# A change to a kernel

A Trainium2 kernel in raw Bass. Each change is traced through the code before it is run; then its result is given, and at the end why.

## The inputs

From the reference program:

~~~python
D_MODEL = 1024
BATCH = 1
SEQ = 256
DEPTH = 2
CHUNK = 64
EPS = 1e-6
PLE_DIM = 256
BRANCH_W = 512
N_BRANCH = 3
GLA_HEADS = 4
GLA_DK = 64
GLA_DV = 128
GLA_RANK = 16
GLA_TAU = 16.0
SB_HEADS = 8
SB_HD = 64
SB_QBLOCK = 128
SWA_QHEADS = 8
SWA_KVHEADS = 2
SWA_GROUP = SWA_QHEADS // SWA_KVHEADS
SWA_HD = 64
SWA_WINDOW = 128
SWA_NCHUNKS = SWA_WINDOW // CHUNK
REL_BUCKETS = 32
REL_MAX_DIST = 128
D_FF = 4 * D_MODEL
IN_SPLITS = (
    GLA_HEADS * GLA_DK,
    GLA_HEADS * GLA_DK,
    GLA_HEADS * GLA_DV,
    GLA_HEADS * GLA_DV,
    GLA_RANK,
    SB_HEADS * SB_HD,
    SB_HEADS * SB_HD,
    SB_HEADS * SB_HD,
    SWA_QHEADS * SWA_HD,
    SWA_KVHEADS * SWA_HD,
    SWA_KVHEADS * SWA_HD,
    N_BRANCH * D_MODEL,
)
IN_WIDTH = sum(IN_SPLITS)
kernel_name = "hybrid_gla_stickbreak_swa_block"
_drawn_inputs = setup_inputs
def setup_inputs(seed: int = 0) -> dict:
    key = jax.random.key(seed)
    ks = jax.random.split(key, 18)
    f32 = jnp.float32
    def nrm(k, shape, scale):
        return jax.random.normal(k, shape, f32) * scale
    return {
        "x": nrm(ks[0], (BATCH, SEQ, D_MODEL), 1.0),
        "p": nrm(ks[1], (DEPTH, BATCH, SEQ, PLE_DIM), 1.0),
        "norm_mix": 1.0 + nrm(ks[2], (DEPTH, D_MODEL), 0.05),
        "w_in": nrm(ks[3], (DEPTH, D_MODEL, IN_WIDTH), D_MODEL ** -0.5),
        "w_a2": nrm(ks[4], (DEPTH, GLA_RANK, GLA_HEADS * GLA_DK), GLA_RANK ** -0.5),
        "b_a": nrm(ks[5], (DEPTH, GLA_HEADS * GLA_DK), 0.1),
        "gla_norm": 1.0 + nrm(ks[6], (DEPTH, GLA_HEADS * GLA_DV), 0.05),
        "sinks": nrm(ks[7], (DEPTH, SWA_QHEADS), 1.0),
        "rel_bias": nrm(ks[8], (REL_BUCKETS, SWA_QHEADS), 0.5),
        "w_branch": nrm(ks[9], (DEPTH, N_BRANCH, BRANCH_W, D_MODEL), BRANCH_W ** -0.5),
        "w_out": nrm(ks[10], (DEPTH, D_MODEL, D_MODEL), D_MODEL ** -0.5),
        "norm_mlp": 1.0 + nrm(ks[11], (DEPTH, D_MODEL), 0.05),
        "w_up": nrm(ks[12], (DEPTH, D_MODEL, D_FF), D_MODEL ** -0.5),
        "w_down": nrm(ks[13], (DEPTH, D_FF, D_MODEL), D_FF ** -0.5),
        "norm_ple": 1.0 + nrm(ks[14], (DEPTH, D_MODEL), 0.05),
        "w_ple": nrm(ks[15], (DEPTH, PLE_DIM, D_MODEL), PLE_DIM ** -0.5),
        "w_ple_gate": nrm(ks[16], (DEPTH, D_MODEL, D_MODEL), D_MODEL ** -0.5),
        "norm_final": 1.0 + nrm(ks[17], (D_MODEL,), 0.05),
    }
def setup_inputs(seed=0):
    import zlib
    import numpy as np
    out = dict(_drawn_inputs(seed))
    spreads = {}
    factors = {'b_a': 3.446, 'gla_norm': 2.852, 'sinks': 8.0, 'norm_ple': 6.916}
    for name, (base, spread) in spreads.items():
        noise = np.random.default_rng([zlib.crc32(name.encode()), seed]).standard_normal(out[name].shape)
        drawn = base * np.exp(spread * noise) if base else spread * noise
        out[name] = __import__('jax').numpy.asarray(drawn.astype(out[name].dtype))
    for name, factor in factors.items():
        out[name] = (out[name] * factor).astype(out[name].dtype)
    return out
~~~

## The kernel

This version passes the check below. Parts that the changes do not touch are left out, as marked.

~~~python
import math
from contextlib import ExitStack
import numpy as np
import concourse.bass as bass
from concourse import mybir
F32 = mybir.dt.float32
F32R = mybir.dt.float32r
I32 = mybir.dt.int32
ALU = mybir.AluOpType
ACT = mybir.ActivationFunctionType
AX = mybir.AxisListType
P = 128
D, S, DEPTH = 1024, 256, 2
DT = D // P
RB = S // P
CHUNK, NC = 64, S // 64
EPS = 1e-6
PLE = 256
BW = 512
BT = BW // P
FF = 4 * D
FT = FF // P
REL_BUCKETS, REL_MAX = 32, 128
SPLITS = dict(qa=256, ka=256, va=512, ra=512, alr=16, qb=512, kb=512, vb=512, qc=512, kc=128, vc=128, gate=3 * D)
# ... lines 25 to 28 left out
IN_WIDTH = _c
RANK = 16
SCALE = 64 ** -0.5
TAU = 16.0
MASKED = -3e38
UNITS = []
UNIT_OF = {}
def _add(name, *units):
    UNIT_OF[name] = len(UNITS)
    UNITS.extend(units)
def _cols(matrix, sub, kt, first, width, step):
    return [(matrix, sub, 0, kt, c, step) for c in range(first, first + width, step)]
# ... lines 41 to 53 left out
U = len(UNITS)
KIND = [max((n for n in UNIT_OF if UNIT_OF[n] <= u), key=lambda n: UNIT_OF[n]) for u in range(U)]
WITHIN = [u - UNIT_OF[KIND[u]] for u in range(U)]
DOWN_K = FT // DT
ROW_MAJOR = ("va", "vb")
BY_VECTOR = ("qa", "ka", "branch0", "branch1", "branch2", "out", "up", "down", "pleg")
GROUPS = []
# ... lines 61 to 71 left out
G = len(GROUPS)
ENDS = [1 + KIND[u].startswith("branch") + 3 * (KIND[u] == "ple") for u in range(U)]
DONE = [sum(ENDS[:u + 1]) for u in range(U)]
GROUPS_OF = {u: [g for g in range(G) if GROUPS[g][0] == u] for u in range(U)}
GROUP_DONE = [DONE[GROUPS[g][0]] - (g != GROUPS_OF[GROUPS[g][0]][-1]) for g in range(G)]
ORDINAL = [sum(1 for h in range(g + 1) if GROUPS[h][2] == GROUPS[g][2]) for g in range(G)]
N_FREED = {e: sum(1 for g in GROUPS if g[2] == e) for e in ("scalar", "vector")}
RAW = 3
SPLIT = 3
BANKS = 2
V_BA, V_GLA, V_MLP, V_PLE, V_MIX, V_SINK = 0, 2, 6, 14, 22, 30
NV = 38
TURNED = 30
VECTORS = ((V_BA, 2, "b_a"), (V_GLA, 4, "gla_norm"), (V_MLP, 8, "norm_mlp"), (V_PLE, 8, "norm_ple"), (V_MIX, 8, "norm_mix"))
ROUNDS = 4
TILE = 384
WIN_LOGITS = [10, 13, 17, 21]
WIN_TURN = [12, 15, 19, 23]
WIN_OUT = [13, 16, 20, 24]
STICK_LOGITS = [14, 18, 22, 26]
STICK_BETWEEN = [16, 20, 24, 28]
STICK_OUT = [17, 21, 25, 29]
def t5_bucket(rel):
    half = REL_BUCKETS // 2
    exact = half // 2
    ret = half if rel > 0 else 0
    n = abs(rel)
    if n < exact:
        return ret + n
    large = exact + int(np.float32(np.log(np.float32(n) / np.float32(exact)))
                        / np.float32(math.log(REL_MAX / exact)) * np.float32(half - exact))
    return ret + min(large, half - 1)
WIN = 192
RELS = 320
C_ID, C_TRI, C_SB, C_GLA, C_SCAN = 0, 128, 256, 384, 512
C_KEEP = 768
C_WIN, C_HOT = 768, 768 + WIN
C_ALL = C_HOT + RELS
def constants():
    c = np.zeros((P, C_ALL), np.float32)
    a, b = np.arange(P)[:, None], np.arange(P)[None, :]
# ... lines 113 to 117 left out
    key = np.arange(WIN)[None, :] - CHUNK
# ... lines 119 to 123 left out
class Signal:
    def __init__(self, sem, per_layer):
        self.sem, self.per_layer = sem, per_layer
    def now(self, i, n):
        return i * self.per_layer + (self.per_layer + n)
    def past(self, i, n):
        return i * self.per_layer + n
def build(nc, A, out):
    with ExitStack() as ctx:
        region = None
        def sb(name, shape, dt=F32, where=None):
            return (where or ctx).enter_context(nc.sbuf_tensor(name, shape, dt))
        def sem(name):
            return ctx.enter_context(nc.semaphore(name))
        pair = [ctx.enter_context(nc.psum_tensor(f"pair{j}", [P, 2, 512], F32)) for j in range(4)]
        M = [pair[b // 2][:, b % 2, :] for b in range(6)]
# ... lines 140 to 147 left out
        const = sb("const", [P, C_KEEP])
# ... lines 149 to 153 left out
        sinks = sb("sinks", [P, DEPTH, 8])
# ... lines 155 to 157 left out
        vec = sb("vec", [P, NV])
# ... lines 159 to 170 left out
        ident = const[:, C_ID:C_ID + P]
# ... lines 172 to 176 left out
            rows = sb("rows", [P, RB, D], where=region)
            vec_rows = sb("vec_rows", [DEPTH * TURNED, P], where=region)
            set_c = sb("set_c", [P, WIN + RELS], where=region)
            rel_w = sb("rel_w", [REL_BUCKETS, 8], where=region)
# ... lines 181 to 205 left out
        with ExitStack() as region:
            u_hi = sb("u_hi", [P, FT, S], F32R, where=region)
            u_lo = sb("u_lo", [P, FT, S], F32R, where=region)
            relu = sb("relu", [P, 2, 2 * S], where=region)
            u_sq = sb("u_sq", [P, 2 * S], where=region)
        sq = work[:, 1280:1792].rearrange("p (k s) -> p k s", k=2)
        sq_sum = work[:, 1792:2304].rearrange("p (k s) -> p k s", k=2)
# ... lines 213 to 219 left out
        go = h[:, 0:4, :]
        gc = h[:, 4:8, :]
        sz = work[:, 0:768].rearrange("p (b n) -> p b n", b=2)
        sl = work[:, 768:1536].rearrange("p (b n) -> p b n", b=2)
        sbeta = work[:, 1536:2304].rearrange("p (b n) -> p b n", b=2)
        toep_dram = nc.dram_tensor("toeplitz", (8, RELS), F32, kind="Internal").ap()
        load_x, load_ident, load_vec, load_late, load_fin = (sem("load_" + n) for n in ("x", "ident", "vec", "late", "fin"))
        setup_pe, setup_act, setup_dve, setup_pool = (sem(n) for n in ("setup_pe", "setup_act", "setup_dve", "setup_pool"))
        toep_out, toep_in = sem("toep_out"), sem("toep_in")
        stored = sem("stored")
        waited = sem("waited")
        fin = {n: sem("fin_" + n) for n in ("pe", "act", "dve")}
        n_slot = [sum(1 for u in range(U) if u % RAW == r) for r in range(RAW)]
        landed = [Signal(sem(f"raw_landed{r}"), 16 * n_slot[r]) for r in range(RAW)]
        small_landed = Signal(sem("small_landed"), 16 * (1 + 1))
        p_landed = Signal(sem("p_landed"), 16)
        per = dict(
# ... lines 237 to 239 left out
            mean_done=3, p_turned=1,
            hi_ready=U, freed_scalar=N_FREED["scalar"], squares=12, root_started=6, x_hi_ready=12, h_hi_ready=4,
            gla_act=15, silu_ready=1, win_act=6 * ROUNDS, stick_act=4 * ROUNDS, o_hi_ready0=1, o_hi_ready1=ROUNDS,
            o_hi_ready2=ROUNDS, gate_ready=3, merged_hi=4, u_sq_ready=16, u_hi_ready=16, p_hi_ready=1, ple_ready=4,
# ... lines 244 to 249 left out
        sig = {n: Signal(sem(n), c) for n, c in per.items() if c}
        def freed(e, i, g, last_layer=False):
            s = sig["freed_" + GROUPS[g][2]]
            e.wait_ge(s.sem, s.past(i, ORDINAL[g]) if last_layer else s.now(i, ORDINAL[g]))
        def on(e, name, i, n):
            e.wait_ge(sig[name].sem, sig[name].now(i, n))
        def before(e, name, i, n):
            e.wait_ge(sig[name].sem, sig[name].past(i, n))
        def alone(e):
            e.sem_inc(waited, 1)
        def tick(ins, name):
            return ins.then_inc(sig[name].sem, 1)
        block = ctx.enter_context(nc.Block())
        @block.sync
        def _(sp):
            for half in range(2):
                f = slice(half * (D // 2), (half + 1) * (D // 2))
                sp.dma_start(rows[:, :, f], A["x"].rearrange("(b p) d -> p b d", p=P)[:, :, f]).then_inc(load_x, 16)
            with sp.Fori(0, DEPTH) as i:
                before(sp, "decay_done", i, 1)
                alone(sp)
                sp.dma_start(w_alr[:], A["w_in"][i].rearrange("(k p) n -> p k n", p=P)[:, :, AT_COL["alr"]:AT_COL["alr"] + RANK]).then_inc(small_landed.sem, 16)
                sp.dma_start(w_a2[:], A["w_a2"][i]).then_inc(small_landed.sem, 16)
                before(sp, "p_turned", i, 1)
                alone(sp)
                sp.dma_start(p_rows[:], A["p"][i].rearrange("(b q) n -> q b n", q=P)).then_inc(p_landed.sem, 16)
                for u, (name, sub, k0, kt, c0, w) in enumerate(UNITS):
                    if u >= RAW:
                        on(sp, "lo_ready", i, u - RAW + 1)
                    else:
                        before(sp, "lo_ready", i, max(v for v in range(U) if v % RAW == u) + 1)
                    alone(sp)
                    src = A[name][i] if sub is None else A[name][i, sub]
                    src = src.rearrange("(k p) n -> p k n", p=P)[:, k0:k0 + kt, c0:c0 + w]
                    sp.dma_start(raw[u % RAW][:].rearrange("p (k n) -> p k n", k=kt), src).then_inc(landed[u % RAW].sem, 16)
            s = sig["products_done"]
            sp.wait_ge(s.sem, s.past(DEPTH, DONE[UNIT_OF["ple"] - 1]))
            sp.dma_start(fin_g[:], A["norm_final"].unsqueeze(0).broadcast_to([P, D])).then_inc(load_fin, 16)
            for n in range(2 * RB):
                b, half = divmod(n, 2)
                f = slice(half * (D // 2), (half + 1) * (D // 2))
                sp.wait_ge(fin["dve"], 5 + n)
                sp.dma_start(out[b * P:(b + 1) * P, f], rows[:, b, f]).then_inc(stored, 16)
            sp.wait_ge(stored, 16 * 2 * RB)
        @block.tensor
        def _(pe):
            def three(dst, hi, lo, m_hi, m_lo, start, stop):
                nc.tensor.matmul(dst, hi, m_hi, start=start, stop=False, skip_group_check=True)
                nc.tensor.matmul(dst, hi, m_lo, start=False, stop=False, skip_group_check=True)
                return nc.tensor.matmul(dst, lo, m_hi, start=False, stop=stop, skip_group_check=True)
            def mm(dst, lhsT, rhs, start=True, stop=True):
                return nc.tensor.matmul(dst, lhsT, rhs, start=start, stop=stop, skip_group_check=True)
            pe.wait_ge(load_ident, 16)
            pe.wait_ge(load_vec, 16 * len(VECTORS))
            nc.tensor.transpose(M[4][:, 0:DEPTH * TURNED], vec_rows[:], ident[0:DEPTH * TURNED, 0:DEPTH * TURNED]).then_inc(setup_pe, 1)
            pe.wait_ge(load_x, 32)
            for g in range(4):
                for k in range(2):
                    for b in range(RB):
                        last = nc.tensor.transpose(M[g][:, k * S + b * P:k * S + (b + 1) * P], rows[:, b, (2 * g + k) * P:(2 * g + k + 1) * P], ident)
                last.then_inc(setup_pe, 1)
            pe.wait_ge(setup_dve, 1)
            pe.wait_ge(load_late, 16 * 4)
            mm(M[5][0:8, 0:RELS], rel_w[:], set_c[0:REL_BUCKETS, WIN:WIN + RELS]).then_inc(setup_pe, 1)
            with pe.Fori(0, DEPTH) as i:
                def mean_of_squares(n):
                    e = pe
                    if n == 0:
                        before(e, "sq_sum_ready", i, 6)
                        before(e, "squares", i, 12)
                    else:
                        on(e, "sq_sum_ready", i, 2 * n)
                        on(e, "squares", i, 4 * n)
                    for j, t in enumerate((sq_sum[:, 0], sq_sum[:, 1], sq[:, 0], sq[:, 1])):
                        last = mm(M[5][:, 0:S], mean_d[:], t, start=j == 0, stop=j == 3)
                    tick(last, "mean_done")
                def unit(u):
                    kind, n = KIND[u], WITHIN[u]
                    _, _, k0, kt, c0, w = UNITS[u]
                    hi = w_hi[u % SPLIT][:].rearrange("p (k n) -> p k n", k=kt)
# ... lines 330 to 393 left out
                for u in range(U):
# ... lines 395 to 520 left out
                    if u == UNIT_OF["out"]:
                        pe.wait_ge(p_landed.sem, p_landed.now(i, 16))
                        for t in range(PLE // P):
                            for b in range(RB):
# ... lines 525 to 527 left out
            for g in range(4):
                pe.wait_ge(sig["x_ready"].sem, sig["x_ready"].past(DEPTH, g + 1))
                for b in range(RB):
                    for k in range(2):
                        last = nc.tensor.transpose(M[2 * b + g // 2][:, (2 * (g % 2) + k) * P:(2 * (g % 2) + k + 1) * P], x[:, 2 * g + k, b * P:(b + 1) * P], ident)
            last.then_inc(fin["pe"], 1)
            pe.wait_ge(sig["sq_sum_ready"].sem, sig["sq_sum_ready"].past(DEPTH, 6))
            pe.wait_ge(sig["squares"].sem, sig["squares"].past(DEPTH, 12))
            for b in range(RB):
                for j, t in enumerate((sq_sum[:, 0], sq_sum[:, 1], sq[:, 0], sq[:, 1])):
                    last = mm(M[5 - b][:, 0:1], t[:, b * P:(b + 1) * P], mean_d[:, 0:1], start=j == 0, stop=j == 3)
            last.then_inc(fin["pe"], 1)
        def split_of(u):
            return (False, DONE[u - SPLIT]) if u >= SPLIT else (True, DONE[max(v for v in range(U) if v % SPLIT == u)])
        @block.scalar
        def _(act):
            copy = nc.scalar.activation
            act.dma_start(const[:], A["constants"][:, 0:C_KEEP]).then_inc(load_ident, 16)
            for c0, n, name in VECTORS:
                act.dma_start(vec_rows[DEPTH * c0:DEPTH * (c0 + n), :], A[name].rearrange("l (a p) -> (l a) p", p=P)).then_inc(load_vec, 16)
            act.preload_act_table_set("natural_log_exp_and_others")
            act.wait_ge(setup_pe, 1)
            copy(vecs[:, 0:DEPTH * TURNED], M[4][:, 0:DEPTH * TURNED], ACT.Copy).then_inc(setup_act, 1)
            def square(j, last_sum):
                if j >= 2:
                    act.wait_ge(sig["sq_sum_ready"].sem, last_sum)
                tick(copy(sq_sum if j == 0 else sq, x[:, 2 * j:2 * j + 2, :], ACT.Square), "squares")
            def high_of_x(j, m):
                dst, g = ((h_hi, vec[:, V_MLP:V_MLP + DT]), (h_hi, vec[:, V_PLE:V_PLE + DT]), (m_hi, g_next[:]))[m]
                for k in (2 * j, 2 * j + 1):
                    last = copy(dst[:, k, :], x[:, k, :], ACT.Copy, scale=g[:, k:k + 1])
                tick(last, "x_hi_ready")
            for j in range(4):
                act.wait_ge(sig["x_ready"].sem, sig["x_ready"].now(-1, j + 1))
                high_of_x(j, 2)
                square(j, sig["sq_sum_ready"].now(-1, 4 + j - 1))
            act.wait_ge(setup_pe, 1 + 4 + 1)
            copy(toep[:], M[5][0:8, 0:RELS], ACT.Copy).then_inc(setup_act, 1)
            with act.Fori(0, DEPTH) as i:
                def split(u):
                    past, n = split_of(u)
                    s = sig["products_done"]
                    act.wait_ge(s.sem, s.past(i, n) if past else s.now(i, n))
                    r = landed[u % RAW]
                    act.wait_ge(r.sem, r.now(i, 16 * (u // RAW + 1)))
                    tick(copy(w_hi[u % SPLIT][:], raw[u % RAW][:], ACT.Copy), "hi_ready")
                def norm(n):
                    on(act, "var_ready", i, n + 1)
                    tick(copy(n_y[:], n_v[:], ACT.Ln), "root_started")
                    on(act, "root_started", i, 2 * n + 1)
                    tick(copy(n_y[:], n_y[:], ACT.Exp, scale=-0.5), "root_started")
                def high_of_h():
                    for j in range(4):
                        on(act, "h_ready", i, 2 * j + 2)
                        tick(copy(h_hi[:, 2 * j:2 * j + 2, :], h[:, 2 * j:2 * j + 2, :], ACT.Copy), "h_hi_ready")
                def empty_late(g):
                    u, n, engine = GROUPS[g]
                    m = {"out": 0, "down": 1, "pleg": 2}.get(KIND[u])
                    if m is not None:
                        square(n, sig["sq_sum_ready"].now(i, 2 * m + n - 1))
                def empty(g):
                    u, n, engine = GROUPS[g]
                    kind = KIND[u]
                    src = ring[g % BANKS]
                    two = src.rearrange("p (k n) -> p k n", k=2)
                    if engine == "vector":
                        f = sig["freed_vector"]
                        if kind in ("out", "down"):
                            act.wait_ge(f.sem, f.now(i, ORDINAL[g]))
                            high_of_x(n, 0 if kind == "out" else 1)
                        if kind == "branch2":
                            on(act, "merged", i, 5 + n)
                            tick(copy(m_hi[:, 2 * n:2 * n + 2, :], h[:, 2 * n:2 * n + 2, :], ACT.Copy), "merged_hi")
                        if kind == "up":
                            act.wait_ge(f.sem, f.now(i, ORDINAL[g]))
                            if n:
                                on(act, "u_lo_ready", i, n)
                            tick(copy(u_sq[:], relu[:, n % 2, :], ACT.Square), "u_sq_ready")
                            tick(copy(u_hi[:, 2 * n:2 * n + 2, :], relu[:, n % 2, :], ACT.Square), "u_hi_ready")
                        if kind == "pleg":
                            act.wait_ge(f.sem, f.now(i, ORDINAL[g]))
                            buf = q_b[:, 2 * (n % 2):2 * (n % 2) + 2, :]
                            tick(copy(buf, buf, ACT.Sigmoid), "ple_gate_ready")
                            on(act, "x_ready", i, n + 1)
                            high_of_x(n, 2)
                        return
                    on(act, "products_done", i, GROUP_DONE[g])
                    if kind == "kcvc":
                        for kv in range(2):
                            for half in range(2):
                                copy(k_c[64 * half:64 * half + 64, kv, :], src[64 * kv:64 * kv + 64, 0:S], ACT.Copy)
                        last = copy(v_c[:], src[:, S:2 * S].rearrange("p (b n) -> p b n", b=RB), ACT.Copy)
                    else:
                        if kind.startswith("gate"):
                            b = int(kind[-1])
                            if b:
                                on(act, "freed_vector", i, ORDINAL[GROUPS_OF[UNIT_OF[f"branch{b - 1}"] + n // 2][n % 2]])
                            else:
                                on(act, "o_hi_ready0", i, 1)
                        dst = {"qa": lambda: q_a[:], "ka": lambda: k_a[:], "qb": lambda: q_b[:, 2 * n:2 * n + 2, :],
                               "kb": lambda: k_b[:, 2 * n:2 * n + 2, :], "qc": lambda: q_c[:, 2 * n:2 * n + 2, :],
                               "ra": lambda: r_t[:, 2 * n:2 * n + 2, :], "va": lambda: v_a[:, :, 256 * n:256 * n + 256],
                               "vb": lambda: v_b[:, :, 256 * n:256 * n + 256]}.get(kind, lambda: gate[:, 2 * n:2 * n + 2, :])()
                        last = copy(dst, two, ACT.Copy)
                    tick(last, "freed_scalar")
                split(0)
                split(1)
                for u in range(U + 1):
                    if u == 1:
                        norm(0)
                        high_of_h()
                    if u == UNIT_OF["up"] + 1:
                        norm(1)
                    if u == UNIT_OF["pleg"] + 1:
                        norm(2)
                    if u:
                        for g in GROUPS_OF[u - 1]:
                            empty(g)
                    if u + 2 < U and u in WIN_LOGITS:
                        split(u + 2)
                    if u == UNIT_OF["ple"]:
                        for j in range(4):
                            on(act, "products_done", i, DONE[u] - 3 + j)
                            tick(copy(gate[:, 2 * j:2 * j + 2, :], M[j].rearrange("p (k n) -> p k n", k=2), ACT.Copy), "ple_ready")
                    if u == 2:
                        on(act, "decay_done", i, 1)
                        on(act, "vec_ready", i, 1)
                        for t in range(2):
                            tick(copy(ga[:, t, :], M[1][:, t * S:(t + 1) * S], ACT.Identity, bias=vec[:, V_BA + t:V_BA + t + 1]), "gla_act")
                        on(act, "gla_dve", i, 1)
                        tick(copy(gb, gb, ACT.Exp), "gla_act")
# ... lines 659 to 705 left out
                    if u in STICK_OUT:
                        t = STICK_OUT.index(u)
                        on(act, "stick_out_done", i, t + 1)
                        tick(copy(o_hi[2][:, t, :], M[5][:, 0:S], ACT.Copy), "o_hi_ready2")
                    if u in STICK_LOGITS:
                        t = STICK_LOGITS.index(u)
                        on(act, "stick_logits_done", i, t + 1)
                        if t == 0:
                            on(act, "gla_dve", i, 24)
                        tick(copy(sz, pair[1][:, :, 0:TILE], ACT.Copy, scale=SCALE), "stick_act")
                        on(act, "stick_dve", i, 4 * t + 1)
                        tick(copy(sl, sl, ACT.Exp), "stick_act")
                        on(act, "stick_act", i, 4 * t + 2)
                        tick(copy(sl, sl, ACT.Ln, bias=1.0), "stick_act")
                    if u in STICK_BETWEEN:
                        t = STICK_BETWEEN.index(u)
                        on(act, "stick_dve", i, 4 * t + 4)
                        tick(copy(sl, sbeta, ACT.Exp), "stick_act")
                    if KIND[min(u, U - 1)].startswith("branch") and WITHIN[u] == 0:
                        b = int(KIND[u][-1])
                        on(act, "freed_scalar", i, ORDINAL[GROUPS_OF[u - 1][0]])
                        tick(copy(gate[:], gate[:], ACT.Sigmoid), "gate_ready")
                        act.preload_act_table_set("natural_log_exp_and_others")
                    if u == UNIT_OF["out"]:
                        on(act, "p_turned", i, 1)
                        tick(copy(p_hi[:], M[0].rearrange("p (k n) -> p k n", k=2), ACT.Copy), "p_hi_ready")
                    if u + 2 < U and u not in WIN_LOGITS:
                        split(u + 2)
                    if u:
                        for g in GROUPS_OF[u - 1]:
                            empty_late(g)
                    if u == U:
                        act.preload_act_table_set("natural_log_exp_and_others")
            act.wait_ge(fin["dve"], 1)
            copy(y_row[:, 1, :], y_row[:, 0, :], ACT.Ln).then_inc(fin["act"], 1)
            act.wait_ge(fin["act"], 1)
            copy(y_row[:, 1, :], y_row[:, 1, :], ACT.Exp, scale=-0.5).then_inc(fin["act"], 1)
        @block.vector
        def _(dve):
            tt, ts, stt = nc.vector.tensor_tensor, nc.vector.tensor_scalar, nc.vector.scalar_tensor_tensor
            nc.vector.memset(mean_d[:], 1.0 / D)
            nc.vector.memset(mean_v[:], 1.0 / P)
            nc.vector.memset(ones[:], 1.0).then_inc(setup_dve, 1)
            nc.vector.memset(vecs[:, DEPTH * TURNED:], 1.0)
            def low_of_x(j, m):
                hi, lo, g = ((h_hi, h_lo, vec[:, V_MLP:V_MLP + DT]), (h_hi, h_lo, vec[:, V_PLE:V_PLE + DT]), (m_hi, m_lo, g_next[:]))[m]
                for k in (2 * j, 2 * j + 1):
                    last = stt(lo[:, k, :], x[:, k, :], g[:, k:k + 1], hi[:, k, :].bitcast(F32), ALU.mult, ALU.subtract)
                tick(last, "x_lo_ready")
            dve.wait_ge(setup_act, 1)
            nc.vector.tensor_copy(g_next[:], vecs[:, DEPTH * V_MIX:DEPTH * V_MIX + DT])
            for j in range(4):
                dve.wait_ge(setup_pe, j + 2)
                tick(nc.vector.tensor_copy(x[:, 2 * j:2 * j + 2, :], M[j].rearrange("p (k n) -> p k n", k=2)), "x_ready")
                if j:
                    dve.wait_ge(sig["x_hi_ready"].sem, sig["x_hi_ready"].now(-1, 8 + j))
                    low_of_x(j - 1, 2)
            dve.wait_ge(sig["x_hi_ready"].sem, sig["x_hi_ready"].now(-1, 8 + 4))
            low_of_x(3, 2)
            dve.wait_ge(load_late, 16 * 4)
            with dve.Fori(0, DEPTH) as i:
                def split(u):
                    on(dve, "hi_ready", i, u + 1)
                    tick(tt(w_lo[u % SPLIT][:], raw[u % RAW][:], w_hi[u % SPLIT][:].bitcast(F32), ALU.subtract), "lo_ready")
                def norm(n):
                    on(dve, "mean_done", i, n + 1)
                    tick(ts(n_v[:], M[5][:, 0:S], EPS, None, ALU.add), "var_ready")
                    on(dve, "root_started", i, 2 * n + 2)
                    tick(stt(n_t[:], n_y[:], -0.5, n_v[:], ALU.mult, ALU.mult), "root_step")
                    on(dve, "root_step", i, 3 * n + 1)
                    tick(tt(n_t[:], n_t[:], n_y[:], ALU.mult), "root_step")
                    on(dve, "root_step", i, 3 * n + 2)
                    tick(stt(n_y[:], n_t[:], 1.5, n_y[:], ALU.add, ALU.mult), "root_step")
                    on(dve, "root_step", i, 3 * n + 3)
                def low_of_h(j):
                    two = slice(2 * j, 2 * j + 2)
                    on(dve, "h_hi_ready", i, j + 1)
                    tick(tt(h_lo[:, two, :], h[:, two, :], h_hi[:, two, :].bitcast(F32), ALU.subtract), "h_lo_ready")
                def empty(g):
                    u, n, engine = GROUPS[g]
                    kind = KIND[u]
                    src = ring[g % BANKS].rearrange("p (k n) -> p k n", k=2)
                    two = slice(2 * n, 2 * n + 2)
                    if engine == "scalar":
                        return
                    on(dve, "products_done", i, GROUP_DONE[g])
                    y2 = n_y[:].unsqueeze(1).broadcast_to([P, 2, S])
                    if kind in ("qa", "ka"):
                        tick(tt((q_a if kind == "qa" else k_a)[:], src, y2, ALU.mult), "freed_vector")
                        return
                    if kind == "up":
                        if n >= 2:
                            on(dve, "u_hi_ready", i, n - 1)
                        tick(stt(relu[:, n % 2, :].rearrange("p (k n) -> p k n", k=2), src, 0.0, y2, ALU.max, ALU.mult), "freed_vector")
                        return
                    if kind == "pleg":
                        buf = q_b[:, 2 * (n % 2):2 * (n % 2) + 2, :]
                        if n >= 2:
                            on(dve, "x_ready", i, n - 1)
                        tick(tt(buf, src, y2, ALU.mult), "freed_vector")
                        on(dve, "ple_gate_ready", i, n + 1)
                        on(dve, "ple_ready", i, n + 1)
                        tick(tt(buf, buf, gate[:, two, :], ALU.mult), "ple_mul")
                        on(dve, "ple_mul", i, n + 1)
                        tick(tt(x[:, two, :], x[:, two, :], buf, ALU.add), "x_ready")
                        on(dve, "x_hi_ready", i, 8 + n + 1)
                        low_of_x(n, 2)
                        return
                    if kind in ("out", "down"):
                        m = 0 if kind == "out" else 1
                        tick(tt(x[:, two, :], x[:, two, :], src, ALU.add), "freed_vector")
                        on(dve, "x_hi_ready", i, 4 * m + n + 1)
                        low_of_x(n, m)
                        return
                    b = int(kind[-1])
                    on(dve, "gate_ready", i, b + 1)
                    if b == 0:
                        tick(tt(h[:, two, :], gate[:, two, :], src, ALU.mult), "freed_vector")
                        return
                    if 4 * (b - 1) + n:
                        on(dve, "merged", i, 4 * (b - 1) + n)
                    tick(tt(gated[:].rearrange("p (k n) -> p k n", k=2), gate[:, two, :], src, ALU.mult), "freed_vector")
                    on(dve, "freed_vector", i, ORDINAL[g])
                    tick(tt(h[:, two, :], h[:, two, :], gated[:].rearrange("p (k n) -> p k n", k=2), ALU.add), "merged")
                    if b == 2:
                        on(dve, "merged_hi", i, n + 1)
                        tick(tt(m_lo[:, two, :], h[:, two, :], m_hi[:, two, :].bitcast(F32), ALU.subtract), "merged_lo")
                def low_of_up(n):
                    on(dve, "u_hi_ready", i, n + 1)
                    two = slice(2 * n, 2 * n + 2)
                    tick(tt(u_lo[:, two, :], u_sq[:].rearrange("p (k n) -> p k n", k=2), u_hi[:, two, :].bitcast(F32), ALU.subtract), "u_lo_ready")
                for c0, n, _ in VECTORS:
                    nc.vector.tensor_copy(vec[:, c0:c0 + n], vecs[:, bass.ds(i * n + DEPTH * c0, n)])
                nc.vector.tensor_copy(vec[:, V_SINK:], sinks[:, bass.ds(i, 1), :].rearrange("p a v -> p (a v)"))
                before(dve, "x_lo_ready", i, 12)
                tick(nc.vector.tensor_copy(g_next[:], vecs[:, bass.ds(i * DT + (DEPTH * V_MIX + DT), DT)]), "vec_ready")
                split(0)
                split(1)
                for u in range(U + 1):
                    if u == 0:
                        dve.wait_ge(small_landed.sem, small_landed.now(i, 32))
                        on(dve, "vec_ready", i, 1)
                        tick(tt(w_alr[:], w_alr[:], vec[:, V_MIX:V_MIX + DT].unsqueeze(2).broadcast_to([P, DT, RANK]), ALU.mult), "alr_weights_ready")
                    if u == 1:
                        norm(0)
                        on(dve, "alr_done", i, 1)
                        tick(tt(alr[:], M[0][0:RANK, 0:S], n_y[0:RANK, :], ALU.mult), "alr_ready")
                    if u == UNIT_OF["up"] + 1:
                        norm(1)
                    if u == UNIT_OF["pleg"] + 1:
# ... lines 856 to 984 left out
                    if u and KIND[u - 1] == "up":
                        low_of_up(WITHIN[u - 1])
            dve.wait_ge(fin["pe"], 2)
            for b in range(RB):
                last = ts(y_row[:, 0, b:b + 1], M[5 - b][:, 0:1], EPS, None, ALU.add)
            last.then_inc(fin["dve"], 1)
            dve.wait_ge(fin["act"], 2)
            stt(y_row[:, 2, :], y_row[:, 1, :], -0.5, y_row[:, 0, :], ALU.mult, ALU.mult).then_inc(fin["dve"], 1)
            dve.wait_ge(fin["dve"], 2)
            tt(y_row[:, 2, :], y_row[:, 2, :], y_row[:, 1, :], ALU.mult).then_inc(fin["dve"], 1)
            dve.wait_ge(fin["dve"], 3)
            stt(y_row[:, 1, :], y_row[:, 2, :], 1.5, y_row[:, 1, :], ALU.add, ALU.mult).then_inc(fin["dve"], 1)
            dve.wait_ge(fin["dve"], 4)
            dve.wait_ge(load_fin, 16)
            for n in range(2 * RB):
                b, half = divmod(n, 2)
                f = slice(half * (D // 2), (half + 1) * (D // 2))
                stt(rows[:, b, f], M[n], y_row[:, 1, b:b + 1], fin_g[:, f], ALU.mult, ALU.mult).then_inc(fin["dve"], 1)
        @block.gpsimd
        def _(pool):
            tt = nc.gpsimd.tensor_tensor
            def add_squares(j, n_squares):
                pool.wait_ge(sig["squares"].sem, n_squares)
                tick(tt(sq_sum, sq_sum, sq, ALU.add), "sq_sum_ready")
            for name, s in sig.items():
                given = {"squares": 4, "sq_sum_ready": 2, "x_ready": 4, "x_hi_ready": 4, "x_lo_ready": 4}.get(name, 0)
                if s.per_layer > given:
                    pool.sem_inc(s.sem, s.per_layer - given)
            for s in (*landed, small_landed, p_landed):
                pool.sem_inc(s.sem, s.per_layer)
            pool.dma_start(set_c[:], A["constants"][:, C_WIN:C_ALL]).then_inc(load_late, 16)
            pool.dma_start(rel_w[:], A["rel_bias"]).then_inc(load_late, 16)
            for l in range(DEPTH):
                pool.dma_start(sinks[:, l, :], A["sinks"][l:l + 1, :].broadcast_to([P, 8])).then_inc(load_late, 16)
            for j in (1, 2):
                add_squares(j, sig["squares"].now(-1, 8 + j + 1))
            pool.wait_ge(setup_act, 2)
            pool.dma_start(toep_dram, toep[:]).then_inc(toep_out, 16)
            pool.wait_ge(toep_out, 16)
            shifted = bass.AP(toep_dram.tensor, 0, [[1, P], [RELS, 8], [1, WIN]])
            pool.dma_start(bias_back[:], shifted).then_inc(toep_in, 16)
            pool.wait_ge(toep_in, 16)
            nc.gpsimd.tensor_tensor(bias[:], bias_back[:, :, ::-1], set_c[:, 0:WIN].unsqueeze(1).broadcast_to([P, 8, WIN]), ALU.add).then_inc(setup_pool, 1)
            with pool.Fori(0, DEPTH) as i:
                before(pool, "products_done", i, DONE[UNIT_OF["ple"] - 1])
                alone(pool)
                nc.gpsimd.memset(a_t[:], 0.0)
                tick(nc.gpsimd.memset(win_p[:, :, P:TILE - WIN], 0.0), "zeroed")
                diag = lambda a: a.rearrange("p e (k n) -> p e k n", k=3)[:, :, 0::2, :]
                mask = sb_mask.unsqueeze(1).unsqueeze(1).broadcast_to([P, 2, 2, P])
                for t in range(ROUNDS):
                    on(pool, "stick_dve", i, 4 * t + 3)
                    tick(tt(diag(sz), diag(sz), mask, ALU.mult), "keep_masked")
                    on(pool, "stick_act", i, 4 * t + 4)
                    tick(tt(diag(sl), diag(sl), mask, ALU.mult), "stick_masked")
                for n in range(3):
                    for j in (1, 2):
                        add_squares(j, sig["squares"].now(i, 4 * n + j + 1))
_INS = ["x", "p", "norm_mix", "w_in", "w_a2", "b_a", "gla_norm", "sinks", "rel_bias", "w_branch", "w_out",
        "norm_mlp", "w_up", "w_down", "norm_ple", "w_ple", "w_ple_gate", "norm_final"]
def kernel(**inputs):
# ... lines 1046 to 1049 left out
    given = {n: np.ascontiguousarray(inputs[n]) for n in _INS}
# ... lines 1051 to 1053 left out
    for n, a in given.items():
        arrays["in_" + n] = a
        aps[n] = nc.dram_tensor("in_" + n, a.shape, mybir.dt.from_np(a.dtype), kind="ExternalInput").ap()
    out = nc.dram_tensor("out", (S, D), F32, kind="ExternalOutput").ap()
# ... lines 1058 to 1061 left out
~~~

## The check

Each version is built for the chip and then run in the instruction-level simulator with its race detector on. The run must end, and the outputs must be finite and agree with the reference within bounds. A version can fail by a data race, a semaphore race, a deadlock, NaN or inf, wrong values, a read of memory that it has not written, or a refusal by the build. The simulator fills memory that was never written with NaN and refuses most reads of bytes that still belong to an earlier tile.

## Change 1, to the kernel above

~~~diff
--- before.py
+++ after.py
@@ -223,7 +223,8 @@
         sl = work[:, 768:1536].rearrange("p (b n) -> p b n", b=2)
         sbeta = work[:, 1536:2304].rearrange("p (b n) -> p b n", b=2)
         toep_dram = nc.dram_tensor("toeplitz", (8, RELS), F32, kind="Internal").ap()
-        load_x, load_ident, load_vec, load_late, load_fin = (sem("load_" + n) for n in ("x", "ident", "vec", "late", "fin"))
+        load_x = [sem(f"load_x{half}") for half in range(2)]
+        load_ident, load_vec, load_rel, load_late, load_fin = (sem("load_" + n) for n in ("ident", "vec", "rel", "late", "fin"))
         setup_pe, setup_act, setup_dve, setup_pool = (sem(n) for n in ("setup_pe", "setup_act", "setup_dve", "setup_pool"))
         toep_out, toep_in = sem("toep_out"), sem("toep_in")
         stored = sem("stored")
@@ -264,7 +265,7 @@
         def _(sp):
             for half in range(2):
                 f = slice(half * (D // 2), (half + 1) * (D // 2))
-                sp.dma_start(rows[:, :, f], A["x"].rearrange("(b p) d -> p b d", p=P)[:, :, f]).then_inc(load_x, 16)
+                sp.dma_start(rows[:, :, f], A["x"].rearrange("(b p) d -> p b d", p=P)[:, :, f]).then_inc(load_x[half], 16)
             with sp.Fori(0, DEPTH) as i:
                 before(sp, "decay_done", i, 1)
                 alone(sp)
@@ -302,14 +303,14 @@
             pe.wait_ge(load_ident, 16)
             pe.wait_ge(load_vec, 16 * len(VECTORS))
             nc.tensor.transpose(M[4][:, 0:DEPTH * TURNED], vec_rows[:], ident[0:DEPTH * TURNED, 0:DEPTH * TURNED]).then_inc(setup_pe, 1)
-            pe.wait_ge(load_x, 32)
+            pe.wait_ge(setup_dve, 1)
             for g in range(4):
+                pe.wait_ge(load_x[g // 2], 16)
                 for k in range(2):
                     for b in range(RB):
                         last = nc.tensor.transpose(M[g][:, k * S + b * P:k * S + (b + 1) * P], rows[:, b, (2 * g + k) * P:(2 * g + k + 1) * P], ident)
                 last.then_inc(setup_pe, 1)
-            pe.wait_ge(setup_dve, 1)
-            pe.wait_ge(load_late, 16 * 4)
+            pe.wait_ge(load_rel, 32)
             mm(M[5][0:8, 0:RELS], rel_w[:], set_c[0:REL_BUCKETS, WIN:WIN + RELS]).then_inc(setup_pe, 1)
             with pe.Fori(0, DEPTH) as i:
                 def mean_of_squares(n):
@@ -542,7 +543,7 @@
         @block.scalar
         def _(act):
             copy = nc.scalar.activation
-            act.dma_start(const[:], A["constants"][:, 0:C_KEEP]).then_inc(load_ident, 16)
+            act.dma_start(ident, A["constants"][:, C_ID:C_ID + P]).then_inc(load_ident, 16)
             for c0, n, name in VECTORS:
                 act.dma_start(vec_rows[DEPTH * c0:DEPTH * (c0 + n), :], A[name].rearrange("l (a p) -> (l a) p", p=P)).then_inc(load_vec, 16)
             act.preload_act_table_set("natural_log_exp_and_others")
@@ -560,7 +561,8 @@
             for j in range(4):
                 act.wait_ge(sig["x_ready"].sem, sig["x_ready"].now(-1, j + 1))
                 high_of_x(j, 2)
-                square(j, sig["sq_sum_ready"].now(-1, 4 + j - 1))
+                if j < 3:
+                    square(j, sig["sq_sum_ready"].now(-1, 4 + j - 1))
             act.wait_ge(setup_pe, 1 + 4 + 1)
             copy(toep[:], M[5][0:8, 0:RELS], ACT.Copy).then_inc(setup_act, 1)
             with act.Fori(0, DEPTH) as i:
@@ -582,8 +584,19 @@
                         tick(copy(h_hi[:, 2 * j:2 * j + 2, :], h[:, 2 * j:2 * j + 2, :], ACT.Copy), "h_hi_ready")
                 def empty_late(g):
                     u, n, engine = GROUPS[g]
+                    kind = KIND[u]
+                    f = sig["freed_vector"]
+                    if kind == "branch2":
+                        on(act, "merged", i, 5 + n)
+                        tick(copy(m_hi[:, 2 * n:2 * n + 2, :], h[:, 2 * n:2 * n + 2, :], ACT.Copy), "merged_hi")
+                    if kind == "up":
+                        act.wait_ge(f.sem, f.now(i, ORDINAL[g]))
+                        if n:
+                            on(act, "u_lo_ready", i, n)
+                        tick(copy(u_sq[:], relu[:, n % 2, :], ACT.Square), "u_sq_ready")
+                        tick(copy(u_hi[:, 2 * n:2 * n + 2, :], relu[:, n % 2, :], ACT.Square), "u_hi_ready")
                     m = {"out": 0, "down": 1, "pleg": 2}.get(KIND[u])
-                    if m is not None:
+                    if m is not None and not (m == 2 and n == 3):
                         square(n, sig["sq_sum_ready"].now(i, 2 * m + n - 1))
                 def empty(g):
                     u, n, engine = GROUPS[g]
@@ -595,15 +608,6 @@
                         if kind in ("out", "down"):
                             act.wait_ge(f.sem, f.now(i, ORDINAL[g]))
                             high_of_x(n, 0 if kind == "out" else 1)
-                        if kind == "branch2":
-                            on(act, "merged", i, 5 + n)
-                            tick(copy(m_hi[:, 2 * n:2 * n + 2, :], h[:, 2 * n:2 * n + 2, :], ACT.Copy), "merged_hi")
-                        if kind == "up":
-                            act.wait_ge(f.sem, f.now(i, ORDINAL[g]))
-                            if n:
-                                on(act, "u_lo_ready", i, n)
-                            tick(copy(u_sq[:], relu[:, n % 2, :], ACT.Square), "u_sq_ready")
-                            tick(copy(u_hi[:, 2 * n:2 * n + 2, :], relu[:, n % 2, :], ACT.Square), "u_hi_ready")
                         if kind == "pleg":
                             act.wait_ge(f.sem, f.now(i, ORDINAL[g]))
                             buf = q_b[:, 2 * (n % 2):2 * (n % 2) + 2, :]
@@ -632,6 +636,8 @@
                     tick(last, "freed_scalar")
                 split(0)
                 split(1)
+                square(3, sig["sq_sum_ready"].past(i, 6))
+                act.preload_act_table_set("natural_log_exp_and_others")
                 for u in range(U + 1):
                     if u == 1:
                         norm(0)
@@ -643,7 +649,9 @@
                     if u:
                         for g in GROUPS_OF[u - 1]:
                             empty(g)
-                    if u + 2 < U and u in WIN_LOGITS:
+                    branch_start = KIND[min(u, U - 1)].startswith("branch") and WITHIN[min(u, U - 1)] == 0
+                    early = u in WIN_LOGITS or branch_start
+                    if u + 2 < U and early:
                         split(u + 2)
                     if u == UNIT_OF["ple"]:
                         for j in range(4):
@@ -721,7 +729,7 @@
                         t = STICK_BETWEEN.index(u)
                         on(act, "stick_dve", i, 4 * t + 4)
                         tick(copy(sl, sbeta, ACT.Exp), "stick_act")
-                    if KIND[min(u, U - 1)].startswith("branch") and WITHIN[u] == 0:
+                    if branch_start:
                         b = int(KIND[u][-1])
                         on(act, "freed_scalar", i, ORDINAL[GROUPS_OF[u - 1][0]])
                         tick(copy(gate[:], gate[:], ACT.Sigmoid), "gate_ready")
@@ -729,13 +737,13 @@
                     if u == UNIT_OF["out"]:
                         on(act, "p_turned", i, 1)
                         tick(copy(p_hi[:], M[0].rearrange("p (k n) -> p k n", k=2), ACT.Copy), "p_hi_ready")
-                    if u + 2 < U and u not in WIN_LOGITS:
+                    if u + 2 < U and not early:
                         split(u + 2)
                     if u:
                         for g in GROUPS_OF[u - 1]:
                             empty_late(g)
-                    if u == U:
-                        act.preload_act_table_set("natural_log_exp_and_others")
+            square(3, sig["sq_sum_ready"].past(DEPTH, 6))
+            act.preload_act_table_set("natural_log_exp_and_others")
             act.wait_ge(fin["dve"], 1)
             copy(y_row[:, 1, :], y_row[:, 0, :], ACT.Ln).then_inc(fin["act"], 1)
             act.wait_ge(fin["act"], 1)
@@ -762,7 +770,6 @@
                     low_of_x(j - 1, 2)
             dve.wait_ge(sig["x_hi_ready"].sem, sig["x_hi_ready"].now(-1, 8 + 4))
             low_of_x(3, 2)
-            dve.wait_ge(load_late, 16 * 4)
             with dve.Fori(0, DEPTH) as i:
                 def split(u):
                     on(dve, "hi_ready", i, u + 1)
@@ -827,19 +834,22 @@
                     tick(tt(gated[:].rearrange("p (k n) -> p k n", k=2), gate[:, two, :], src, ALU.mult), "freed_vector")
                     on(dve, "freed_vector", i, ORDINAL[g])
                     tick(tt(h[:, two, :], h[:, two, :], gated[:].rearrange("p (k n) -> p k n", k=2), ALU.add), "merged")
-                    if b == 2:
-                        on(dve, "merged_hi", i, n + 1)
-                        tick(tt(m_lo[:, two, :], h[:, two, :], m_hi[:, two, :].bitcast(F32), ALU.subtract), "merged_lo")
+                    if b == 2 and n % 2:
+                        for n in (n - 1, n):
+                            two = slice(2 * n, 2 * n + 2)
+                            on(dve, "merged_hi", i, n + 1)
+                            tick(tt(m_lo[:, two, :], h[:, two, :], m_hi[:, two, :].bitcast(F32), ALU.subtract), "merged_lo")
                 def low_of_up(n):
                     on(dve, "u_hi_ready", i, n + 1)
                     two = slice(2 * n, 2 * n + 2)
                     tick(tt(u_lo[:, two, :], u_sq[:].rearrange("p (k n) -> p k n", k=2), u_hi[:, two, :].bitcast(F32), ALU.subtract), "u_lo_ready")
+                split(0)
                 for c0, n, _ in VECTORS:
                     nc.vector.tensor_copy(vec[:, c0:c0 + n], vecs[:, bass.ds(i * n + DEPTH * c0, n)])
+                dve.wait_ge(load_late, 16 * 3)
                 nc.vector.tensor_copy(vec[:, V_SINK:], sinks[:, bass.ds(i, 1), :].rearrange("p a v -> p (a v)"))
                 before(dve, "x_lo_ready", i, 12)
                 tick(nc.vector.tensor_copy(g_next[:], vecs[:, bass.ds(i * DT + (DEPTH * V_MIX + DT), DT)]), "vec_ready")
-                split(0)
                 split(1)
                 for u in range(U + 1):
                     if u == 0:
@@ -1006,16 +1016,17 @@
             def add_squares(j, n_squares):
                 pool.wait_ge(sig["squares"].sem, n_squares)
                 tick(tt(sq_sum, sq_sum, sq, ALU.add), "sq_sum_ready")
-            for name, s in sig.items():
-                given = {"squares": 4, "sq_sum_ready": 2, "x_ready": 4, "x_hi_ready": 4, "x_lo_ready": 4}.get(name, 0)
+            pool.dma_start(set_c[:], A["constants"][:, C_WIN:C_ALL]).then_inc(load_rel, 16)
+            pool.dma_start(rel_w[:], A["rel_bias"]).then_inc(load_rel, 16)
+            for l in range(DEPTH):
+                pool.dma_start(sinks[:, l, :], A["sinks"][l:l + 1, :].broadcast_to([P, 8])).then_inc(load_late, 16)
+            pool.dma_start(const[:, P:], A["constants"][:, P:C_KEEP]).then_inc(load_late, 16)
+            for name, s in sorted(sig.items(), key=lambda item: item[0] != "lo_ready"):
+                given = {"squares": 3 + 1, "sq_sum_ready": 2, "x_ready": 4, "x_hi_ready": 4, "x_lo_ready": 4}.get(name, 0)
                 if s.per_layer > given:
                     pool.sem_inc(s.sem, s.per_layer - given)
             for s in (*landed, small_landed, p_landed):
                 pool.sem_inc(s.sem, s.per_layer)
-            pool.dma_start(set_c[:], A["constants"][:, C_WIN:C_ALL]).then_inc(load_late, 16)
-            pool.dma_start(rel_w[:], A["rel_bias"]).then_inc(load_late, 16)
-            for l in range(DEPTH):
-                pool.dma_start(sinks[:, l, :], A["sinks"][l:l + 1, :].broadcast_to([P, 8])).then_inc(load_late, 16)
             for j in (1, 2):
                 add_squares(j, sig["squares"].now(-1, 8 + j + 1))
             pool.wait_ge(setup_act, 2)
~~~

### Trace

1. The diff, in order.
- `load_x` becomes two semaphores, and `load_rel` is new.
- SP's halves of `rows` tick `load_x[half]`.
- PE: the `setup_dve` wait moves ahead of the transposes, each `g` waits on `load_x[g // 2]`, and the `M[5]` product waits on `load_rel` 32.
- ACT's first DMA fills only `ident`.
- ACT: set-up `square(3)` and the pleg `square(3)` leave their places. One runs after `split(1)` in each layer and one after the loop, each followed by the table preload.
- ACT: the branch2 `m_hi` copy and the up squares move from `empty` to `empty_late`.
- ACT: `split(u+2)` is early at branch starts too.
- DVE: the `load_late` wait moves into the loop (48), `split(0)` goes before the `vec` copies, and `merged_lo` is done in pairs.
- Pool: DMAs come first, `const[:, P:]` is a third `load_late` DMA, and `lo_ready` is incremented first.

2. Set-up loads. Half 0 of `rows` is columns 0:512. Groups g = 0, 1 read tiles 0 to 3, which are those columns; g = 2, 3 read 512:1024 after `load_x[1]`. `load_rel` gets 16 each from `set_c` and `rel_w`, so 32 needs both. `load_late` gets two sinks plus `const[:, P:]`, 48. Every wait takes the full sum, which agrees with the Trainium skill's page on DMA: only the full count says that the data has landed. `setup_dve` is ticked by DVE after three memsets and before any DVE wait, so the earlier PE wait cannot cycle.

3. Who reads `const[:, P:]` before it lands? DVE waits 48 before `vec_ready`, and `alr_weights_ready` follows. PE's decay work comes after `alr_ready`, which follows from that. Pool reads `sb_mask` only after `on(pool, "stick_dve", i, 4 * t + 3)`, a DVE tick past the same wait. Pool's read of `set_c` follows `setup_act` 2, which follows `setup_pe` 6, which follows `load_rel` 32. The remaining PE and DVE uses are partly left out; the printed chain covers those visible.

4. Squares counts. Pool gives 12 - 4 = 8. Set-up now ticks 3, giving 11. Pool's set-up adds wait for 10 and 11: met by j = 0, 1, then j = 2. Layer 0 then runs `square(3, past(0,6))`, a wait for 6 on `sq_sum_ready`: pool 4 + 2 adds = 6. Squares reach 12, and `before(pe, "squares", 0, 12)` is 12.
Layer 0 adds 4 + 4 + 3 = 11, reaching 23. Its last pool add waits `now(0, 11)` = 23. Layer 1's `square(3)` waits for 12 (6 + 6) and brings squares to 24, the value PE waits for. After layer 1 the count is 35; the last `square(3)` waits for 18 and gives 36 = `past(2, 12)`. Every count agrees.

5. Is `sq` or `x` disturbed in the longer gap? `square(3)` overwrites `sq` only after pool's last add. Anything that reuses `work` must already come after the mean has read `sq`, and that mean waits for this square. The next write to `x` is the `out` addition, behind PE's mean and norm. The added instruction's ACT neighbours are `split(1)` and the preload; neither `split(0)` nor `split(1)` needs the mean of that layer. PE's remaining layer-0 products do not wait for squares 12 of the new layer. `Ln` at `norm(0)` comes after the preload, so the table is right.

6. Early split at a branch start: could `split(u+2)` wait for something ACT issues later? It needs `DONE[u-1]`, and u-1 is a gate unit (the line `GROUPS_OF[u - 1][0]` with `freed_scalar`). `empty` has just waited `GROUP_DONE` of its last group, the same value. The raw slot needs `lo_ready` of unit u-1, split by DVE steps earlier. No new wait results.

7. The up squares after `split(u+2)`. That split needs PE's unit u-1, whose bank needs group g-2 freed. DVE freed it after `u_hi_ready` n-1 of an earlier step, which ACT issued then. `low_of_up(n)` waits `u_hi_ready` n+1 at the end of DVE's step; ACT reaches it after the split, and `u_lo_ready` n came one step before. The first trip (n = 0) skips the `u_lo_ready` wait; at n = 15, step down0, the split needs only up's products. `relu[n % 2]` is still guarded by `u_hi_ready`.

8. The branch2 pairs. DVE n = 0: wait `merged` 4, tick 5. n = 1: wait 5, tick 6, then wait `merged_hi` 1 and 2. ACT in `empty_late` waits for 5 and 6 and ticks both. Had DVE kept one at a time, group 0 would wait before group 1 was freed while ACT's split needs `DONE[u-1]`; the pairing removes that wait. For n = 3 the numbers are 7, 8 and `merged_hi` 3, 4. The reassigned `n` is not used later in the call.

9. At u = out, ACT now waits `p_turned` before it makes `merged_hi` 3 and 4. If PE ran `unit(out)` before the p transposes, that unit would need `merged_lo` 4 and a cycle would close. The call's position is in left-out lines. The printed turn block waits only for `p_landed` and sits at the end of the loop body; three left-out lines would fit transpose, tick and another statement. The printed lines show no cycle, but they do not exclude one.

10. DVE's earlier `split(0)` needs `hi_ready` from ACT, which needs no `vec_ready` before u = 2. The raw tile needs SP, released in layer 0 by pool's increments, which depend on no DVE work, and in layer 1 by DVE's `lo_ready` ticks of layer 0, which come earlier. `w_lo` slot readers are past, since ACT's split waited on products.

11. Weighing: counts, loads and pairings agree. The riskiest new access is `square(3)` on `sq` at layer start, closed by `sq_sum_ready` `past(i, 6)`. The remaining doubt is the `p_turned` order. A pass is the likelier forecast, with a deadlock as the alternative.

Verdict before the run: it passes the check (chance of passing: 80 in 100).

### Result

The version passed the check.

## Why change 1 passed

A near version failed with a semaphore race:

~~~text
SemaphoreRace: PE (I-736) waits for semaphore $100 load_x >= 16, which can be met by SP (I-52) (incremented it to 16) and also by SP (I-53) (incremented it to 32): on hardware the wait may pass after either.
~~~

From that version to this one:

~~~diff
--- before.py
+++ after.py
@@ -224,5 +224,6 @@
         sbeta = work[:, 1536:2304].rearrange("p (b n) -> p b n", b=2)
         toep_dram = nc.dram_tensor("toeplitz", (8, RELS), F32, kind="Internal").ap()
-        load_x, load_ident, load_vec, load_rel, load_late, load_fin = (sem("load_" + n) for n in ("x", "ident", "vec", "rel", "late", "fin"))
+        load_x = [sem(f"load_x{half}") for half in range(2)]
+        load_ident, load_vec, load_rel, load_late, load_fin = (sem("load_" + n) for n in ("ident", "vec", "rel", "late", "fin"))
         setup_pe, setup_act, setup_dve, setup_pool = (sem(n) for n in ("setup_pe", "setup_act", "setup_dve", "setup_pool"))
         toep_out, toep_in = sem("toep_out"), sem("toep_in")
@@ -265,5 +266,5 @@
             for half in range(2):
                 f = slice(half * (D // 2), (half + 1) * (D // 2))
-                sp.dma_start(rows[:, :, f], A["x"].rearrange("(b p) d -> p b d", p=P)[:, :, f]).then_inc(load_x, 16)
+                sp.dma_start(rows[:, :, f], A["x"].rearrange("(b p) d -> p b d", p=P)[:, :, f]).then_inc(load_x[half], 16)
             with sp.Fori(0, DEPTH) as i:
                 before(sp, "decay_done", i, 1)
@@ -305,5 +306,5 @@
             pe.wait_ge(setup_dve, 1)
             for g in range(4):
-                pe.wait_ge(load_x, 16 * (g // 2 + 1))
+                pe.wait_ge(load_x[g // 2], 16)
                 for k in range(2):
                     for b in range(RB):
~~~

The place where the near version broke is PE's start on half of `x`. Groups g = 0, 1 transpose columns 0:512 of `rows` and g = 2, 3 the rest. The old kernel needed no split, because `pe.wait_ge(load_x, 32)` asked for the full sum of both DMAs.

The near version kept one `load_x` and waited for `16 * (g // 2 + 1)`, so 16 for the first two groups. SP issues both DMAs with no wait between them. The message names a PE wait for 16 that I-52 or I-53 can meet; the printed wait with that value is the one before g = 0, 1. The message states the fault: one wait, two increments that can satisfy it. Neither DMA's increment is ordered after the wait or after the other's.

The Trainium skill's DMA page gives the chip's reason: engines finish independently, and a DMA in flight can fill another's count before the first has landed. A wait for the whole 32 is not open to this.

`load_x = [sem(f"load_x{half}") for half in range(2)]`, the tick on `load_x[half]` and `pe.wait_ge(load_x[g // 2], 16)` give each semaphore one DMA, so 16 is its full count. `load_rel` at 32 and `load_late` at 48 likewise wait for every DMA that ticks them. The near version was not run on a chip.

The trace in hindsight. The forecast was right. Step 2 covers the place where the near version failed, while step 11 named `square(3)` as the riskiest access: each half has its own semaphore, and every set-up load wait takes the full sum. It did not spell out that 16 on a shared semaphore would have been ambiguous.

In step 7, `u_hi_ready` n-1 is the wait by the own number of group g-2; counted from the number of group g it is n-3, and the argument stands. The recount of squares holds: 8 + 3 = 11, then 12, 23, 24, 35 and 36.

Step 9 left the PE order of `unit(out)` and the p transposes open in left-out lines, and its remark on the three left-out lines was a guess; the pass shows that no cycle closes there in the simulator. Steps 3 and 5 also rested on unprinted uses of `const` and `work`, on which the simulator reported no race.

To carry over. When a wait for several DMAs' total is cut into earlier partial waits, check that each part has its own semaphore, or that each increment the wait does not count is ordered after the wait or after the increments it counts; otherwise a partial count on a shared one does not say which DMA landed.
